# A change to a kernel

A Trainium2 kernel in raw Bass. Each change is traced through the code before it is run; then its result is given, and at the end why.

## The inputs

From the reference program:

~~~python
D_MODEL = 1024
BATCH = 1
SEQ = 256
DEPTH = 2
DEC_BATCH = 8
DEC_SEQ = 16
PAST_LEN = 512
CHUNK = 64
Q_BLOCK = 128
HEAD_DIM = 64
H_SB = 6
H_FOX = 6
H_DSA = 6
MIX_W = 6 * 64
IDX_HEADS = 4
IDX_DIM = 64
TOPK_MAX = 256
N_BRANCH = 3
D_FF = 2816
ROPE_THETA = 10000.0
EPS = 1e-6
FFN_RES = 0.5
N_MOD = 9
N_NORM = 6
SPLIT_SIZES = (3 * MIX_W, 3 * MIX_W, H_FOX, 3 * MIX_W, IDX_HEADS * IDX_DIM, IDX_DIM, IDX_HEADS, N_BRANCH * D_MODEL)
N_IN = 9 * MIX_W + H_FOX + IDX_HEADS * IDX_DIM + IDX_DIM + IDX_HEADS + N_BRANCH * D_MODEL
kernel_name = 'hybrid_streaming_sb_fox_dsa_step'
_drawn_inputs = setup_inputs
def setup_inputs(seed: int = 0) -> dict:
    key = jax.random.key(seed)
    ks = jax.random.split(key, 21)
    def nrm(k, shape):
        return jax.random.normal(k, shape, dtype=jnp.float32)
    kv_sb = (DEPTH, DEC_BATCH, PAST_LEN, H_SB, HEAD_DIM)
    kv_fox = (DEPTH, DEC_BATCH, PAST_LEN, H_FOX, HEAD_DIM)
    kv_dsa = (DEPTH, DEC_BATCH, PAST_LEN, H_DSA, HEAD_DIM)
    return {
        'x_prompt': nrm(ks[0], (BATCH, SEQ, D_MODEL)),
        'x_sample': nrm(ks[1], (DEC_BATCH, DEC_SEQ, D_MODEL)),
        'cache_sb_k': nrm(ks[2], kv_sb),
        'cache_sb_v': nrm(ks[3], kv_sb),
        'cache_fox_k': nrm(ks[4], kv_fox),
        'cache_fox_v': nrm(ks[5], kv_fox),
        'cache_fox_logf': jax.nn.log_sigmoid(1.0 + 0.5 * nrm(ks[6], (DEPTH, DEC_BATCH, PAST_LEN, H_FOX))),
        'cache_dsa_k': nrm(ks[7], kv_dsa),
        'cache_dsa_v': nrm(ks[8], kv_dsa),
        'cache_dsa_kidx': nrm(ks[9], (DEPTH, DEC_BATCH, PAST_LEN, IDX_DIM)),
        'c_prompt': nrm(ks[10], (BATCH, D_MODEL)),
        'c_sample': nrm(ks[11], (DEC_BATCH, D_MODEL)),
        'norm_g': 1.0 + 0.05 * nrm(ks[12], (DEPTH, N_NORM, D_MODEL)),
        'w_ada': nrm(ks[13], (DEPTH, D_MODEL, N_MOD * D_MODEL)) * (0.5 * D_MODEL ** -0.5),
        'b_ada': 0.02 * nrm(ks[14], (DEPTH, N_MOD * D_MODEL)),
        'ffn_w_in': nrm(ks[15], (DEPTH, 2, D_MODEL, 2 * D_FF)) * D_MODEL ** -0.5,
        'ffn_w_out': nrm(ks[16], (DEPTH, 2, D_FF, D_MODEL)) * D_FF ** -0.5,
        'w_in': nrm(ks[17], (DEPTH, D_MODEL, N_IN)) * D_MODEL ** -0.5,
        'b_forget': 1.0 + 0.1 * nrm(ks[18], (DEPTH, H_FOX)),
        'w_branch': nrm(ks[19], (DEPTH, N_BRANCH, MIX_W, D_MODEL)) * MIX_W ** -0.5,
        'w_out': nrm(ks[20], (DEPTH, D_MODEL, D_MODEL)) * D_MODEL ** -0.5,
    }
def setup_inputs(seed=0):
    import zlib
    import numpy as np
    out = dict(_drawn_inputs(seed))
    spreads = {}
    factors = {}
    for name, (base, spread) in spreads.items():
        noise = np.random.default_rng([zlib.crc32(name.encode()), seed]).standard_normal(out[name].shape)
        drawn = base * np.exp(spread * noise) if base else spread * noise
        out[name] = __import__('jax').numpy.asarray(drawn.astype(out[name].dtype))
    for name, factor in factors.items():
        out[name] = (out[name] * factor).astype(out[name].dtype)
    return out
~~~

## The kernel

This version passes the check below. Parts that the changes do not touch are left out, as marked.

~~~python
import concourse.bass as bass
from concourse import mybir
from contextlib import ExitStack, contextmanager
ALU = mybir.AluOpType
ACT = mybir.ActivationFunctionType
AXX = mybir.AxisListType.X
F32 = mybir.dt.float32
P = 128
D = 1024
KD = D // P
NPROMPT = 256
NB = 8
NT = 16
NSAMPLE = NB * NT
T = NPROMPT + NSAMPLE
TT = T // P
DEPTH = 2
PAST = 512
KEYS = PAST + NT
PC = PAST // P
NH = 6
HD = 64
NPAIR = NH // 2
MIX = NH * HD
NBR = 3
SB, FOX, DSA = range(NBR)
IH = 4
FF = 2816
NFF = FF // P
NC = 9
NMOD = 9
EPS = 1e-6
SCALE = HD ** -0.5
TOPK_P = NPROMPT // 4
TOPK_S = KEYS // 4
NEG = -1e30
TAKEN = -3e38
COL_QKV = [0, 3 * MIX, 6 * MIX + NH]
COL_F = 6 * MIX
COL_IDX = 9 * MIX + NH
NIDX = IH * HD + HD + IH
COL_GATE = COL_IDX + NIDX
GATE_FIRST = [0, 1, 2]
GATE_INDEX = [3, 4, 5]
# ... lines 45 to 53 stand in the diff
N_ADA, N_ADA_FIRST = 18, 4
PAIRS = NFF
PLAIN, AHEAD = 2, 2
PLAIN_BANK = (4, 1)
SEVENS = PAIRS - PLAIN
KF = NFF // 2
SLAB = [(0, 6), (6, 5)]
SEVEN_OUT = 3
ADA_PAIR = {(0, 0): (4, 7, 10, 13, 16, 19), (0, 1): (5, 9, 13, 17), (1, 0): (4, 7, 10, 13, 16, 19), (1, 1): ()}
ADA_BASE = {(0, 0): N_ADA_FIRST, (0, 1): N_ADA, (1, 0): N_ADA + N_ADA_FIRST, (1, 1): 2 * N_ADA}
ADA_TILE, ADA_UNIT = (4, 8), range(6)
N_ADA_PROJ = len(ADA_TILE) + len(ADA_UNIT)
COEF_NORM, COEF_GAIN = (1, 2, 3, 4, 5, 6), (2, 3, 3, 5, 6, 6)
R_IN = [0, 0]
R_OUT = [R_IN[0] + N_IN - 1, 0]
R_PROJ = R_OUT[0] + N_OUT
R_GATE = R_PROJ + N_PROJ
R_BRANCH = R_GATE + N_GATE - 1
R_WOUT = R_BRANCH + N_BRANCH
R_IN[1] = R_WOUT + N_WOUT
R_OUT[1] = R_IN[1] + N_IN - 1
RINGS = R_OUT[1] + N_OUT
PROJ = [6, 7, 9, 8, 0, 1, 2, 3, 4, 5]
PLAIN_PROJ = 3
SEVEN_PROJ = N_PROJ - PLAIN_PROJ
PROJ_ORDER = [(0, 0), (1, 0), (0, 1), (0, 2), (1, 1), (1, 2), (2, 0), (2, 1), (2, 2)]
PTILES = len(PROJ_ORDER)
HALF = T // 2
GROUP = [slice(0, HALF), slice(HALF, T)]
PROMPT_PART = [slice(0, HALF), slice(HALF, NPROMPT)]
UNIT = 4
NU = NB * NPAIR // UNIT
NSTEP = NU * NBR
NCACHE = NB * NBR
KBUF, VBUF = 3, 4
def unit_groups(s):
    return [(s // NU * NB + g // NPAIR, g % NPAIR) for g in range(s % NU * UNIT, s % NU * UNIT + UNIT)]
def unit_spans(s):
    out, i = [], 0
    while i < UNIT:
        n, a = unit_groups(s)[i]
        k = min(NPAIR - a, UNIT - i)
        out.append((i, i + k, n % NB, a))
        i += k
    return out
def last_part(s):
    before = [u for u in GATE_UNIT if u < s]
    return GATE_UNIT[max(before)] if before else None
def last_unit(n):
    return divmod(NPAIR * n + NPAIR - 1, UNIT)
assert TOPK_P % 8 == 0 and TOPK_S // 8 == 2 * NB
def program(nc, t):
    with ExitStack() as ctx:
        def sb(name, width):
            return ctx.enter_context(nc.sbuf_tensor(name, [P, width], F32))
        def sem(name):
            return ctx.enter_context(nc.semaphore(name))
        X = sb("X", KD * T)[:, :].rearrange("p (k t) -> p k t", k=KD)
        HR = sb("H", KD * T)
        H = HR[:, :].rearrange("p (k t) -> p k t", k=KD)
        BIG = sb("BIG", 24 * T)
        QR = sb("QR", 12960)
        RING = sb("RING", 2 * 4096)
        QKTR = sb("QKT", NBR * 2 * NPAIR * NPROMPT)
        QKT = QKTR[:, :].rearrange("p (r i a t) -> p r i a t", r=NBR, i=2, a=NPAIR)
        QBLKR = sb("QBLK", NBR * NPAIR * NB * 32)
        QBLK = QBLKR[:, :].rearrange(
            "p (r a b c) -> p r a b c", r=NBR, a=NPAIR, b=NB)
        OTR = sb("OT", NBR * NPAIR * T)
        OT = OTR[:, :].rearrange("p (g t) -> p g t", t=T)
        MOD = [sb(f"MOD{l}", NMOD * KD * NC)[:, :].rearrange("p (m c) -> p m c", c=NC) for l in range(DEPTH)]
        BG = [sb(f"BG{l}", 120) for l in range(DEPTH)]
        MASKR = sb("MASKS", 3 * 2 * NPROMPT)
# ... lines 127 to 208 left out
        KC = QKTR[:, 0:KBUF * PC * MIX].rearrange("p (s c w) -> p s c w", s=KBUF, c=PC)
# ... lines 210 to 224 left out
        PS = ctx.enter_context(nc.psum_tensor("PS", [P, 8, 512], F32))
# ... lines 226 to 228 left out
        def sems(name):
            return [sem(f"{name}_{g}") for g in "ab"]
# ... lines 231 to 268 left out
        k_full = [sem(f"k_full{i}") for i in range(KBUF)]
# ... lines 270 to 272 left out
        kt_ready, kt_free = sem("kt_ready"), sem("kt_free")
# ... lines 274 to 304 left out
        def _(sp):
# ... lines 306 to 400 left out
                    sp.wait_ge(y_ready[1], b * KD + KD)
                load_in(l, f, 2)
            load_first_in(0, 0)
            sp.dma_start(MASKS, t["k_masks"]).then_inc(in_k, 16)
            sp.dma_start(ROPE, t["k_rope"]).then_inc(in_k, 16)
            sp.dma_start(OWN[:, :], t["k_own"]).then_inc(in_k, 16)
            sp.dma_start(MSB[:, :], t["k_msb"]).then_inc(in_k, 16)
            sp.dma_start(MFOX[:, :], t["k_mfox"]).then_inc(in_k, 16)
            for l in range(DEPTH):
                sp.dma_start(BF[:, l * NH:(l + 1) * NH], t["b_forget"][l:l + 1, :].to_broadcast([P, NH])).then_inc(in_k, 16)
            for l in range(DEPTH):
                first_two_in(l, 0)
                swiglu_weights(l, 0)
                w = t["w_in"][l].rearrange("(k p) n -> p k n", p=P)
                for i in range(N_PROJ):
                    r = R_PROJ + i
                    if i == 0:
                        sp.wait_ge(half_used, l * 8 + 4)
                    elif i == 1:
                        sp.wait_ge(y_ready[1], 3 * l * KD + KD)
                    elif i <= 4:
                        sp.wait_ge(p_ready, l * PTILES + (4, 6, 9)[i - 2])
                    else:
                        sp.wait_ge(p2_ready, l * SEVEN_PROJ + i - 4)
                    kind = PROJ[i]
                    if kind < 9:
                        load(l, r, by_k(l, r, w, COL_QKV[kind // 3] + (kind % 3) * MIX, MIX))
                    else:
                        d = ring(l, r, KD, NIDX + NH)
                        load(l, r, [(d[:, :, 0:NIDX], w[:, :, COL_IDX:COL_IDX + NIDX]),
                                    (d[:, :, NIDX:NIDX + NH], w[:, :, COL_F:COL_F + NH])])
                    if i in (1, 2):
                        proj_ada(l, i - 1)
                    elif i >= 4:
                        proj_ada(l, i - 2)
                    if i == 4:
                        for c in range(PC):
                            sp.dma_start(LFC[:, c * 48:c * 48 + 48].rearrange("p (b h) -> p b h", b=NB),
                                         t["cache_fox_logf"][l][:, c * P:c * P + P, :].rearrange("b p h -> p b h")).then_inc(gc_full, 16)
                        for c in range(PC):
                            sp.dma_start(KIC[:, c, :].rearrange("p (b d) -> p b d", b=NB),
                                         t["cache_dsa_kidx"][l][:, c * P:c * P + P, :].rearrange("b p d -> p b d")).then_inc(ki_full, 16)
                    if i == 7:
                        sp.wait_ge(nf_stored, l * 16 + 16)
                        for b in range(NB):
                            sp.dma_start(GS[b * NH:(b + 1) * NH, PAST:KEYS],
                                         t["o_fox_logf_s"][l, b].rearrange("t h -> h t"),
                                         allow_slow_non_contiguous=True).then_inc(gn_full, 16)
                    if i == 9:
                        sp.wait_ge(g_ready, l * 2 + 2)
                        sp.dma_start(g_p, RSTD[0:NH, 0:NPROMPT]).then_inc(g_stored, 16)
                        sp.dma_start(g_s.rearrange("(g t) k -> g t k", t=NT),
                                     GX[0:48, :][:, None, :].to_broadcast([48, NT, KEYS])).then_inc(gs_stored, 16)
                def gates(g):
                    r = R_GATE + g - 1
                    if g <= 2:
                        sp.wait_ge(p2_ready, l * SEVEN_PROJ + SEVEN_PROJ - 2 + g)
                    else:
                        sp.wait_ge(gate_ready, l * 24 + 3 * (g - 1))
                    load(l, r, by_k(l, r, w, COL_GATE + g * MIX, MIX))
                for g in range(1, 4):
                    gates(g)
                sp.wait_ge(g_stored, l * 16 + 16)
                sp.wait_ge(gs_stored, l * 16 + 16)
                sp.wait_ge(is_done, l + 1)
                sp.dma_start(GB, g_p.rearrange("(o h) k -> o h k", o=1).to_broadcast([P, NH, NPROMPT])).then_inc(gb_full, 16)
                gates(4)
                gates(5)
                sp.wait_ge(stored, l * 208 + 208)
                settle(sp)
                sp.wait_ge(s_ready, l * 6 + 6)
                settle(sp)
                def load_keys(n):
# ... lines 474 to 481 stand in the diff
                for n in range(KBUF):
                    load_keys(n)
                gates(6)
                for s in range(-2, NSTEP):
                    for n in range(KBUF, NCACHE):
                        if last_unit(n - KBUF)[0] == s + 2:
                            load_keys(n)
                    if s == -1:
                        gates(7)
                    if s == max(ROUND_S):
                        sp.wait_ge(msk_ready, l * 3 + 3)
                        for b in range(NB):
                            sp.dma_start(m_s[b * NH * NT:(b + 1) * NH * NT, :].rearrange("(h t) k -> t h k", t=NT),
                                         WKS[b * NT:(b + 1) * NT, :][:, None, :].to_broadcast([NT, NH, KEYS])).then_inc(msk_stored, 16)
                w = t["w_branch"][l].rearrange("n (k p) d -> p (n k) d", p=P)
                for i in range(N_BRANCH):
                    r = R_BRANCH + i
                    if i < 2:
                        sp.wait_ge(gate_ready, l * 24 + 21 + 3 * i)
                        sp.wait_ge(msk_stored, (l + 1) * NB * 16)
                    else:
                        sp.wait_ge(br_ready, l * 24 + 6 * (i - 1))
                    load(l, r, by_k(l, r, w, i * 256, 256, k=9))
                w = t["w_out"][l].rearrange("(k p) n -> p k n", p=P)
                for i in range(N_WOUT):
                    r = R_WOUT + i
                    sp.wait_ge(br_ready, l * 24 + 18 + 6 * i)
                    load(l, r, by_k(l, r, w, i * 512, 512))
                load_first_in(l, 1)
                if l + 1 < DEPTH:
                    sp.dma_start(MASKS, t["k_masks"]).then_inc(in_k, 16)
                first_two_in(l, 1)
                swiglu_weights(l, 1)
        @block.tensor
        def _(pe):
            def full(l, r):
                n = l * RINGS + r
                pe.wait_ge(slot_full[n % 2], 32 * (n // 2 + 1))
            pe.wait_ge(in_x, 32)
            pe.wait_ge(in_id, 16)
            for g in range(6):
                pe.wait_ge(xt_free, g + 1)
                for j in range(4):
                    k, tt = 4 * (g % 2) + j, g // 2
                    mm = pe.transpose(PS[:, g % 2, j * P:(j + 1) * P],
                                      qr(tt * 1024 + k * P, P), IDENT[:, :])
                mm.then_inc(xt_ready, 1)
            pe.wait_ge(c_ready, 1)
            for k in range(KD):
                mm = pe.transpose(PS[:, 2, k * NC:(k + 1) * NC], BIG[0:NC, 3 * D + k * P:3 * D + (k + 1) * P], IDENT[0:NC, 0:NC])
            mm.then_inc(ct_ready, 1)
            pe.wait_ge(c_silu, 1)
            def sums(q, g):
                for k in range(KD):
                    j = k % 4
                    pe.wait_ge(sq_ready[g], 8 * q + k + 1)
                    mm = pe.matmul(PS[32 * j:32 * j + 32, 6 + g, 0:HALF], ONES[:, :], SQ[:, k, GROUP[g]], start=(k < 4), stop=(k >= 4))
                mm.then_inc(sums_ready[g], 1)
            def mean(q, g):
                pe.wait_ge(sums_copied[g], q + 1)
                pe.matmul(PS[:, 6 + g, 0:HALF], MEAN[:, :], VAR[:, GROUP[g]], start=True, stop=True).then_inc(ms_ready[g], 1)
            def ada_unit(w, bank=6, col=0):
                for k in range(KD):
                    for j in range(4):
                        mm = pe.matmul(PS[32 * j:32 * j + 32, bank, col:col + P], CT[:, k, :], w[:, k, j * P:(j + 1) * P],
                                       start=(k == 0), stop=(k == KD - 1))
                mm.then_inc(acc_ready, 1)
            def ada_turned(a, bank=7):
                pe.wait_ge(ar_ready, a + 1)
                pe.wait_ge(mod_free, a + 1)
                pe.transpose(PS[:, bank, 0:P], AR[:, :], IDENT[:, :]).then_inc(mod_ready, 1)
            def ada_in_turn(a):
                pe.wait_ge(ada_full, 32 * (a - N_ADA_FIRST + 1))
# ... lines 555 to 746 left out
            for l in range(DEPTH):
# ... lines 748 to 903 left out
                    mm.then_inc(is_ready, 1)
                def prompt_scores(it):
                    r, qt = it // 2, it % 2
                    if it:
                        pe.wait_ge(z_taken, l * 6 + it)
                    for h in range(NH):
                        s = slice(64 * (h % 2), 64 * (h % 2) + 64)
                        mm = pe.matmul(PS[:, 2 * (h % 2) + h // 4, (h // 2 % 2) * 256:(h // 2 % 2) * 256 + 256],
                                       QKT[s, r, 0, h // 2, qt * P:(qt + 1) * P], QKT[s, r, 1, h // 2, :],
                                       start=True, stop=True)
                    mm.then_inc(s_ready, 1)
                pe.wait_ge(it_free, l * 8 + 10)
                for h in range(IH):
                    if h >= 2:
                        pe.wait_ge(relu_ready, l * 6 + 1)
                        gate_tile(GATE_SCORE[h - 2], h - 2, 0)
                        pe.wait_ge(relu_ready, l * 6 + (h + 1))
                    for half in range(2):
                        for bp in range(4):
                            mm = pe.matmul(PS[32 * bp:32 * bp + 32, 4 + 2 * (h % 2) + half, 0:264], QIP[:, h, bp, :],
                                           KIT[:, bp, half * 264:(half + 1) * 264], start=True, stop=True)
                    mm.then_inc(is_ready, 1)
                pe.wait_ge(gate_taken, l * 24 + GATE_SCORE[-1] + 1)
                prompt_scores(0)
                pe.wait_ge(relu_ready, l * 6 + 5)
                gate_tile(GATE_PROMPT[0][0], 4, 0)
                prompt_scores(1)
                pe.wait_ge(relu_ready, l * 6 + 6)
                for i, n in enumerate(GATE_PROMPT[0][1:]):
                    gate_tile(n, 4 + i, (n, 0)[i])
                pe.wait_ge(gate_taken, l * 24 + GATE_PROMPT[0][-1] + 1)
                for it in range(6):
                    r = it // 2
                    pe.wait_ge(p_done, l * 6 + (it + 1))
                    for g in range(3):
                        n = 3 * it + g
                        if n >= 2:
                            pe.wait_ge(pt_copied, l * 18 + (n - 1))
                        for j in range(4):
                            mm = pe.transpose(PS[:, 5 + n % 2, j * P:(j + 1) * P],
                                              EP[:, 2 * g + j // 2, (j % 2) * P:(j % 2 + 1) * P], IDENT[:, :])
                        mm.then_inc(pt_ready, 1)
                    if it + 2 < 6:
                        prompt_scores(it + 2)
                    if it:
                        pe.wait_ge(po_copied, l * 6 + it)
                    pe.wait_ge(pt_copied, l * 18 + (3 * it + 3))
                    for h in range(NH):
                        for kt in range(2):
                            mm = pe.matmul(PS[64 * (h % 2):64 * (h % 2) + 64, 7, (h // 2) * P:(h // 2 + 1) * P],
                                           VT[:, r, kt, h * HD:(h + 1) * HD],
                                           PTP[:, (h % 2) * NPAIR + h // 2, kt, :],
                                           start=(kt == 0), stop=(kt == 1))
                    mm.then_inc(pv_out, 1)
                    if it == 4:
                        pe.wait_ge(gate_taken, l * 24 + GATE_PROMPT[4][0] + 1)
                    if it + 1 < 6:
                        for i, n in enumerate(GATE_PROMPT[it + 1]):
                            gate_tile(n, 4 + i, GATE_PROMPT[it][-1] + 1)
                        if len(GATE_PROMPT[it + 1]) > 1:
                            pe.wait_ge(gate_taken, l * 24 + GATE_PROMPT[it + 1][-1] + 1)
                pe.wait_ge(po_copied, l * 6 + 6)
                def turn_group(s, i, bank):
                    n, a = unit_groups(s)[i]
                    pe.wait_ge(k_full[n % KBUF], l * (NCACHE // KBUF * 16) + 16 * (n // KBUF + 1))
                    for c in range(PC):
                        mm = pe.transpose(PS[:, bank, c * P:(c + 1) * P], KC[:, n % KBUF, c, a * P:(a + 1) * P], IDENT[:, :])
                    return mm
                def part_copied(s):
                    if last_part(s):
                        n, half = last_part(s)
                        if half:
                            pe.wait_ge(gate_taken, l * 24 + n + 1)
# ... lines 977 to 984 stand in the diff
                    for i in range(3):
                        mm = turn_group(s, i, i)
                    mm.then_inc(kt_ready, 1)
                def gate_part(s):
                    n, half = GATE_UNIT[s]
                    r = R_GATE + n // 3 - 1
# ... lines 991 to 998 stand in the diff
                                       start=(k == 0), stop=(k == KD - 1))
                    mm.then_inc(gate_ready if half else half_ready, 1)
                def scores(s):
                    pe.wait_ge(kt_free, 3 * (l * NSTEP + s) + 4)
                    if l or s:
                        pe.wait_ge(sz_taken, l * NSTEP + s)
                    if s >= 2:
                        pe.wait_ge(sn_copied, l * NSTEP + s - 1)
                    for half in range(2):
                        for i, (n, a) in enumerate(unit_groups(s)):
                            mm = pe.matmul(PS[32 * i:32 * i + 32, 4 + half, 0:264], QBLK[:, n // NB, a, n % NB, :],
                                           KT[s % 2][:, i, half * 264:(half + 1) * 264], start=True, stop=True)
                    mm.then_inc(ss_ready, 1)
                def values(s):
                    for n in sorted({n for n, _ in unit_groups(s)}):
                        pe.wait_ge(v_full[n % VBUF], l * (NCACHE // VBUF * 32) + 32 * (n // VBUF + 1))
                    pe.wait_ge(ou_ready, l * NSTEP + s + 1)
                    if l or s:
                        pe.wait_ge(o_free, l * NSTEP + s)
                    pe.wait_ge(st_copied, l * NSTEP + s + 1)
                    pe.wait_ge(sn_copied, l * NSTEP + s + 1)
                    for c in range(PC + 1):
                        k = P if c < PC else NT
                        for i, (n, a) in enumerate(unit_groups(s)):
                            v = VC[n % VBUF][:, c, a * P:(a + 1) * P] if c < PC else VN[n % VBUF][0:NT, a * P:(a + 1) * P]
                            mm = pe.matmul(PS[32 * i:32 * i + 32, 7, 0:P], PTS[0:k, c, i * 32:(i + 1) * 32], v,
                                           start=(c == 0), stop=(c == PC))
                    mm.then_inc(pv_ready, 1)
                def output(s):
                    pe.wait_ge(ou_ready, l * NSTEP + s + 2)
                    settle(pe)
                    pe.matmul(PS[:, 7, P:P + UNIT * NT], OU[s % 2], OWN_ROW, start=True, stop=True).then_inc(o_ready, 1)
                def turn_probs(s):
                    if s < NU:
                        pe.wait_ge(ps_ready, l * NU + s + 1)
                    else:
                        pe.wait_ge(es_ready, l * NSTEP + s + 1)
                    if s:
                        pe.wait_ge(st_copied, l * NSTEP + s)
                    for c in range(PC):
                        mm = pe.transpose(PS[:, 6, c * P:(c + 1) * P], ES[s % 2][:, c * P:(c + 1) * P], IDENT[:, :])
                    mm.then_inc(st_ready, 1)
                def turn_new_probs(s):
                    if s + 1 < NSTEP:
                        pe.wait_ge(sz_taken, l * NSTEP + s + 2)
                    pe.transpose(PS[0:NT, 4, 3 * P:4 * P], ES[s % 2][:, PAST:KEYS], IDENT[:, :]).then_inc(st_ready, 1)
                def step(s):
                    if s < NSTEP:
                        scores(s)
                    if 2 <= s:
                        values(s - 2)
                    if s >= 3:
                        output(s - 3)
# ... lines 1052 to 1067 stand in the diff
                output(NSTEP - 1)
                pe.wait_ge(o_free, l * NSTEP + NSTEP + 1)
                for i in range(N_BRANCH):
                    full(l, R_BRANCH + i)
                    w = ring(l, R_BRANCH + i, 9, 256)
                    for m in range(2):
                        for n in range(NBR):
                            pe.wait_ge(br_free, l * 24 + (6 * i + 3 * m + n + 1))
                            for k in range(NPAIR):
                                mm = pe.matmul(PS[:, n, 0:T], w[:, 3 * n + k, m * P:(m + 1) * P], OT[:, 3 * n + k, :],
                                               start=(k == 0), stop=(k == NPAIR - 1))
                            mm.then_inc(br_ready, 1)
                b = 3 * l + 1
                pe.wait_ge(br_free, l * 24 + 27)
                for m in range(KD):
                    r = R_WOUT + m // 4
                    if m % 4 == 0:
                        full(l, r)
                    w = ring(l, r, KD, 512)
                    pe.wait_ge(y_free[0], 8 * b + m + 1)
                    for k in range(KD):
                        if m == 0:
                            pe.wait_ge(mg_ready, l * 8 + k + 1)
                        mm = pe.matmul(PS[:, m % 2, 0:HALF], w[:, k, (m % 4) * P:(m % 4 + 1) * P], MG[:, k, GROUP[0]],
                                       start=(k == 0), stop=(k == KD - 1))
                    mm.then_inc(y_ready[0], 1)
                for m in range(KD):
                    w = ring(l, R_WOUT + m // 4, KD, 512)
                    if m >= 4:
                        pe.wait_ge(y_free[1], 8 * b + m - 1)
                    for k in range(KD):
                        mm = pe.matmul(PS[:, 2 + (m + 2) % 4, 0:HALF], w[:, k, (m % 4) * P:(m % 4 + 1) * P], MG[:, k, GROUP[1]],
                                       start=(k == 0), stop=(k == KD - 1))
                        if m == 0 and k == 4:
                            sums(2 * b + 1, 0)
                        if m == 1 and k == 2:
                            mean(2 * b + 1, 0)
                        if m == 4 and k == 2:
                            sums(2 * b + 2, 0)
                        if m == 5 and k == 0:
                            mean(2 * b + 2, 0)
                    mm.then_inc(y_ready[1], 1)
                swiglu_in(l, 1)
                swiglu_out(l, 1)
            def turned_out(tt):
                for g in range(2):
                    n = 2 * tt + g
                    pe.wait_ge(xt_free, 6 + n + 1)
                    for j in range(4):
                        k = 4 * g + j
                        mm = pe.transpose(PS[:, g, j * P:(j + 1) * P], X[:, k, tt * P:(tt + 1) * P], IDENT[:, :])
                    mm.then_inc(xt_ready, 1)
            pe.wait_ge(y_free[0], 8 * 5 + 10)
            pe.wait_ge(x_ready[0], 56)
            turned_out(0)
            sums(11, 1)
            mean(11, 1)
            pe.wait_ge(x_ready[1], 56)
            turned_out(1)
            turned_out(2)
        @block.scalar
        def _(act):
            begin, link = chained(act, ach)
            A = nc.scalar.activation
            act.wait_ge(in_c, 32)
            A(BIG[0:NC, D:2 * D], BIG[0:NC, 0:D], ACT.Sigmoid).then_inc(c_act, 1)
            for g in range(6):
                act.wait_ge(xt_ready, g + 1)
                ins = A(X[:, 4 * (g % 2):4 * (g % 2) + 4, (g // 2) * P:(g // 2 + 1) * P],
                        PS[:, g % 2, :].rearrange("p (k t) -> p k t", k=4), ACT.Copy)
                ins.then_inc(xt_free, 1)
            act.wait_ge(xt_free, 2 + 6)
            act.sem_inc(x_turned, 1)
# ... lines 1141 to 1227 left out
            for l in range(DEPTH):
# ... lines 1229 to 1345 left out
                    begin()
                    link(A(QIT[:, :, tt * P:(tt + 1) * P], PS[:, 5 + tt, 0:2 * P].rearrange("p (a t) -> p a t", a=2), ACT.Copy))
                    A(KITP[:, tt * P:(tt + 1) * P], PS[:, 5 + tt, 2 * P:3 * P], ACT.Copy).then_inc(it_free, 1)
                take_gate(GATE_INDEX[1], 1)
                act.wait_ge(it_ready, l * 8 + 3)
                begin()
                for par in range(2):
                    s = slice(64 * par, 64 * par + 64)
                    for h in range(IH):
                        dst = QIP[s, h, :, NT * par:NT * par + NT]
                        src = PS[s, 5, h * P:(h + 1) * P].rearrange("p (i z t) -> p i z t", z=2, t=NT)[:, :, par, :]
                        ins = A(dst, src, ACT.Copy)
                        if par == 0 or h < IH - 1:
                            link(ins)
                ins.then_inc(it_free, 1)
                act.wait_ge(it_ready, l * 8 + 4)
                begin()
                src = PS[:, 6, 0:P].rearrange("p (i z t) -> p i z t", z=2, t=NT)
                link(A(KIT[0:64, :, PAST:KEYS], src[0:64, :, 0, :], ACT.Copy))
                A(KIT[64:128, :, PAST:KEYS], src[64:128, :, 1, :], ACT.Copy).then_inc(it_free, 1)
                take_gate(GATE_INDEX[2], 2)
                for bp in range(4):
                    act.wait_ge(it_ready, l * 8 + (5 + bp))
                    A(KIT[:, bp, 0:PAST], PS[:, 5 + bp % 2, :], ACT.Copy).then_inc(it_free, 1)
                act.wait_ge(g_stored, l * 16 + 16)
                act.wait_ge(gs_stored, l * 16 + 16)
                for n in range(6):
                    act.wait_ge(is_ready, l * 6 + (n + 1))
                    act.wait_ge(relu_free, l * 6 + (n + 1))
                    if n < 2:
                        A(RL.rearrange("p (h k) -> p h k", h=IH), PS[:, 2 * n:2 * n + 2, :].rearrange("p b (h k) -> p (b h) k", h=2),
                          ACT.Relu, scale=1 / 16).then_inc(relu_ready, 1)
                    else:
                        A(RL[:, 0:KEYS].rearrange("p (s k) -> p s k", s=2), PS[:, 4 + 2 * (n % 2):6 + 2 * (n % 2), 0:264],
                          ACT.Relu, scale=1 / 16).then_inc(relu_ready, 1)
                        if n in (2, 4):
                            take_gate(GATE_SCORE[n // 2 - 1], n // 2 - 1)
                def exponentials(it):
                    r = it // 2
                    z = ZP[it % 2]
                    p = 24 * (it % 2)
                    begin()
                    act.wait_ge(z_ready, l * 6 + (it + 1))
                    if r == SB:
                        for i in range(2):
                            link(A(LP[:, i * NPAIR:(i + 1) * NPAIR, :], z[i], ACT.Sigmoid, scale=-1.0))
                        for i in range(2):
                            ins = A(EP[:, i * NPAIR:(i + 1) * NPAIR, :], z[i], ACT.Sigmoid)
                            if i == 0:
                                link(ins)
                    else:
                        for h in range(NH):
                            ins = A(EP[:, h, :], z[h // NPAIR][:, h % NPAIR, :], ACT.Exp, bias=ST[:, p + h:p + h + 1],
                                    accum_out=ST[:, p + 8 + h:p + 9 + h])
                            if h < NH - 1:
                                link(ins)
                    ins.then_inc(e_ready, 1)
                take_gate(GATE_PROMPT[0][0], 4)
                exponentials(0)
                for i, n in enumerate(GATE_PROMPT[0][1:]):
                    take_gate(n, 4 + i)
                for it in range(6):
                    r = it // 2
                    for g in range(3):
                        act.wait_ge(pt_ready, l * 18 + (3 * it + g + 1))
                        A(PTP[:, 2 * g:2 * g + 2, :, :], PS[:, 5 + (3 * it + g) % 2, :].rearrange("p (h k q) -> p h k q", h=2, k=2),
                          ACT.Copy).then_inc(pt_copied, 1)
                    if it + 1 < 6:
                        exponentials(it + 1)
                    act.wait_ge(pv_out, l * 6 + (it + 1))
                    A(OT[:, 3 * r:3 * r + 3, (it % 2) * P:(it % 2 + 1) * P],
                      PS[:, 7, 0:MIX].rearrange("p (a q) -> p a q", a=NPAIR), ACT.Copy).then_inc(po_copied, 1)
                    if it + 1 < 6:
# ... lines 1419 to 1429 stand in the diff
                    n, half = GATE_UNIT[s]
                    if half:
                        act.wait_ge(gate_ready, l * 24 + n + 1)
                    else:
                        act.wait_ge(half_ready, l * GATE_HALVES + n - GATE_FIRST_UNIT)
                    A(G[:, n, GROUP[half]], PS[:, 3, 0:HALF], ACT.Copy).then_inc(gate_taken if half else half_taken, 1)
                def step(s):
                    e = ES[s % 2]
                    p = s % 4
                    if s < NSTEP:
                        begin()
                        act.wait_ge(zs_ready, l * NSTEP + s + 3)
                        if s < NU:
                            link(A(LS, ZS, ACT.Sigmoid, scale=-1.0))
                            A(e, ZS, ACT.Sigmoid).then_inc(es_ready, 1)
                        else:
                            A(e, ZS, ACT.Exp, bias=ST[:, p:p + 1], accum_out=ST[:, 8 + p:9 + p]).then_inc(es_ready, 1)
                    if PROBS_ACT and 1 <= s <= NU:
                        act.wait_ge(st_ready, 2 * (l * NSTEP + s - 1) + 1)
# ... lines 1449 to 1465 stand in the diff
                for m in range(KD):
                    g = G[:, m::KD, :]
                    A(g, g, ACT.Sigmoid).then_inc(gate_open, 1)
                b = 3 * l + 1
                nc.scalar.preload_act_table_set("natural_log_exp_and_others")
                act.wait_ge(coef_ready, COEF_GAIN[b])
                for m in range(KD):
                    take_y(b, m, 0)
                rstd(2 * b + 1, 0)
                take_y(b, 0, 1)
                take_y(b, 1, 1)
                squares_of_x(b + 1, 0, range(4))
                take_y(b, 2, 1)
                squares_of_x(b + 1, 0, range(4, KD))
                take_y(b, 3, 1)
                rstd(2 * b + 2, 0)
                take_y(b, 4, 1)
                modulate_prompt(b + 1, 0, range(4))
                take_y(b, 5, 1)
                modulate_prompt(b + 1, 0, range(4, KD))
                take_y(b, 6, 1)
                take_y(b, 7, 1)
                take_rest(b)
                swiglu_in(l, 1)
                take_ffn(l, 1)
                if l + 1 < DEPTH:
                    take_rest(b + 1)
            def taken_out(tt):
                for g in range(2):
                    n = 2 * tt + g
                    act.wait_ge(xt_ready, 6 + n + 1)
                    A(YOUT[:, tt * D + g * 512:tt * D + g * 512 + 512], PS[:, g, :], ACT.Copy).then_inc(xt_free, 1)
                act.wait_ge(xt_free, 8 + 2 * tt + 2)
                if tt < 2:
                    act.dma_start(t["o_y_p"][0, tt * P:(tt + 1) * P, :], YOUT[:, tt * D:(tt + 1) * D]).then_inc(out_stored, 16)
                else:
                    act.dma_start(t["o_y_s"].rearrange("b t d -> (b t) d"), YOUT[:, tt * D:(tt + 1) * D]).then_inc(out_stored, 16)
            taken_out(0)
            rstd(11, 1)
            taken_out(1)
            taken_out(2)
            act.wait_ge(out_stored, 48)
        @block.gpsimd
        def _(pool):
            for l in range(DEPTH):
                def load_values(n):
                    r, b = divmod(n, NB)
                    cv = t[("cache_sb_v", "cache_fox_v", "cache_dsa_v")[r]]
                    pool.dma_start(VC[n % VBUF], cv[l, b].rearrange("(c p) h d -> p c (h d)", p=P)).then_inc(v_full[n % VBUF], 16)
                def load_new_values(n):
                    r, b = divmod(n, NB)
                    nv = t[("o_sb_v_s", "o_fox_v_s", "o_dsa_v_s")[r]]
                    pool.dma_start(VN[n % VBUF][0:NT, :], nv[l, b].rearrange("t h d -> t (h d)")).then_inc(v_full[n % VBUF], 16)
                def load_bias(s):
                    if s < NU + 2:
                        pool.wait_ge(zs_ready, l * NSTEP + s + 1)
                    else:
                        pool.wait_ge(bx_free, l * 2 * NU + s - NU - 1)
                    if s == NU + 1:
                        pool.wait_ge(ps_ready, (l + 1) * NU)
                    settle(pool)
                    rows = (g_s, m_s)[s // NU - FOX]
                    pool.dma_start(BX[s % 2], rows[s % NU * P:(s % NU + 1) * P, :]).then_inc(bx_full[s % 2], 16)
                pool.wait_ge(p_done, l * 6 + 2)
                load_values(0)
                pool.wait_ge(z_taken, l * 6 + 4)
                load_values(1)
                pool.wait_ge(po_copied, l * 6 + 6)
                pool.wait_ge(stored, l * 208 + 208)
                load_new_values(0)
                load_new_values(1)
                for n in range(2, VBUF):
                    load_values(n)
                    load_new_values(n)
                for s in range(NSTEP):
# ... lines 1541 to 1545 left out
                    for n in range(VBUF, NCACHE):
                        if last_unit(n - VBUF)[0] == s - 1:
# ... lines 1548 to 1552 left out
        def _(dve):
            begin, link = chained(dve, vch)
            V = nc.vector
            for s, n in ((xt_free, 2), (gu_free, 3), (y_free[0], 2), (y_free[1], 2), (mod_free, 1), (bg_free, 1), (p_free, 3), (qk_free, 2),
                         (it_free, 2), (relu_free, 1), (o_free, 1), (kt_free, 1), (pv_ready, 2), (ou_ready, 1), (br_free, 3),
# ... lines 1558 to 1820 left out
            def choose(qt, rounds):
                for _ in range(rounds):
# ... lines 1823 to 1840 left out
            for l in range(DEPTH):
# ... lines 1842 to 2044 left out
                def step(s):
# ... lines 2046 to 2074 left out
                    if s in ROUND_S:
                        choose_some(sum(n for i, n in ROUND_S.items() if i < s), ROUND_S[s])
                    if s == max(ROUND_S):
# ... lines 2078 to 2131 left out
def kernel(**inputs):
# ... lines 2133 to 2143 left out
    return tuple(r.results[0][n] for n, _ in _OUTS)
~~~

## The check

Each version is built for the chip and then run in the instruction-level simulator with its race detector on. The run must end, and the outputs must be finite and agree with the reference within bounds. A version can fail by a data race, a semaphore race, a deadlock, NaN or inf, wrong values, a read of memory that it has not written, or a refusal by the build. The simulator fills memory that was never written with NaN and refuses most reads of bytes that still belong to an earlier tile.

## Change 1, to the kernel above

~~~diff
--- before.py
+++ after.py
@@ -45,9 +45,9 @@
 GATE_SCORE = [6, 7]
 GATE_PROMPT = [[8, 9, 10], [11, 12], [13], [14], [15], [16]]
 GATE_FIRST_UNIT = 17
-GATE_UNIT = {u: (18 + i // 2, i % 2) for i, u in enumerate((0, 1, 2, 4, 5, 7, 9, 11, 13, 15, 17, 18))}
+GATE_UNIT = {u: (18 + i // 2, i % 2) for i, u in enumerate((0, 1, 3, 4, 6, 7, 9, 10, 12, 13, 15, 16))}
 ROUND_P = {0: 2, 2: 3, 3: 3}
-ROUND_S = {0: 1, 1: 2, 2: 2, 4: 2, 5: 2, 6: 1, 7: 3, 8: 1, 9: 3}
+ROUND_S = {0: 2, 1: 2, 3: 2, 4: 2, 5: 1, 6: 3, 7: 3, 9: 2}
 GATE_HALVES = len(GATE_UNIT) // 2
 PROBS_ACT = True
 N_IN, N_OUT, N_PROJ, N_GATE, N_BRANCH, N_WOUT = 11, 8, 10, 8, 4, 2
@@ -474,8 +474,8 @@
                     r, b = divmod(n, NB)
                     ck = t[("cache_sb_k", "cache_fox_k", "cache_dsa_k")[r]]
                     if n >= KBUF:
-                        u, _ = last_unit(n - KBUF)
-                        sp.wait_ge(kt_ready, 2 * (l * NSTEP + u) + 2)
+                        u, i = last_unit(n - KBUF)
+                        sp.wait_ge(kt_ready, 2 * (l * NSTEP + u) + 1 + i // 3)
                         settle(sp)
                     sp.dma_start(KC[:, n % KBUF, :, :],
                                  ck[l, b].rearrange("(c p) h d -> p c (h d)", p=P)).then_inc(k_full[n % KBUF], 16)
@@ -977,8 +977,7 @@
                         else:
                             pe.wait_ge(half_taken, l * GATE_HALVES + n - GATE_FIRST_UNIT)
                 def turn_fourth(s):
-                    pe.wait_ge(kt_free, 3 * (l * NSTEP + s) + 1)
-                    part_copied(s - 2)
+                    part_copied(s - 1)
                     turn_group(s, 3, 3).then_inc(kt_ready, 1)
                 def turn_three(s):
                     pe.wait_ge(kt_free, 3 * (l * NSTEP + s) + 1)
@@ -991,8 +990,7 @@
                     if half == 0 and n % 3 == 0:
                         full(l, r)
                     part_copied(s)
-                    if s + 2 < NSTEP:
-                        pe.wait_ge(kt_free, 3 * (l * NSTEP + s + 2) + 2)
+                    pe.wait_ge(kt_free, 3 * (l * NSTEP + min(s + 2, NSTEP)) + 1)
                     w = ring(l, r, KD, MIX)
                     for k in range(KD):
                         mm = pe.matmul(PS[:, 3, 0:HALF], w[:, k, (n % 3) * P:(n % 3 + 1) * P], H[:, k, GROUP[half]],
@@ -1052,16 +1050,16 @@
                     if 1 <= s <= NSTEP:
                         turn_probs(s - 1)
                         turn_new_probs(s - 1)
-                    if s + 2 < NSTEP:
-                        turn_fourth(s + 2)
-                        turn_three(s + 2)
                     if s in GATE_UNIT:
                         gate_part(s)
+                    if s + 2 < NSTEP:
+                        turn_three(s + 2)
+                        turn_fourth(s + 2)
+                turn_three(0)
                 turn_fourth(0)
-                turn_three(0)
                 gate_tile(GATE_FIRST_UNIT, 4, GATE_FIRST_UNIT)
+                turn_three(1)
                 turn_fourth(1)
-                turn_three(1)
                 pe.wait_ge(gate_taken, l * 24 + GATE_FIRST_UNIT + 1)
                 for s in range(NSTEP + 2):
                     step(s)
@@ -1419,11 +1417,11 @@
                         for i, n in enumerate(GATE_PROMPT[it + 1]):
                             take_gate(n, (4, 5)[i])
                 def turned_fourth(s):
-                    act.wait_ge(kt_ready, 2 * (l * NSTEP + s) + 1)
+                    act.wait_ge(kt_ready, 2 * (l * NSTEP + s) + 2)
                     A(KT[s % 2][:, 3, 0:PAST], PS[:, 3, :], ACT.Copy).then_inc(kt_free, 1)
                 def turned_three(s):
                     g = s % NU * UNIT
-                    act.wait_ge(kt_ready, 2 * (l * NSTEP + s) + 2)
+                    act.wait_ge(kt_ready, 2 * (l * NSTEP + s) + 1)
                     A(KT[s % 2][:, 0:3, 0:PAST], PS[:, 0:3, :], ACT.Copy).then_inc(kt_free, 1)
                     A(KT[s % 2][:, :, PAST:KEYS], KNT[s // NU][:, g:g + UNIT, :], ACT.Copy).then_inc(kt_free, 1)
                 def take_part(s):
@@ -1449,17 +1447,17 @@
                         if s >= 2:
                             act.wait_ge(pv_ready, l * NSTEP + s + 1)
                         A(PTS[:, 0:PC, :], PS[:, 6, :].rearrange("p (c q) -> p c q", q=P), ACT.Copy).then_inc(st_copied, 1)
-                    if s + 2 < NSTEP:
-                        turned_fourth(s + 2)
-                        turned_three(s + 2)
                     if s in GATE_UNIT:
                         take_part(s)
+                    if s + 2 < NSTEP:
+                        turned_three(s + 2)
+                        turned_fourth(s + 2)
                 act.wait_ge(po_copied, l * 6 + 6)
+                turned_three(0)
                 turned_fourth(0)
-                turned_three(0)
                 take_gate(GATE_FIRST_UNIT, 4)
+                turned_three(1)
                 turned_fourth(1)
-                turned_three(1)
                 for s in range(NSTEP + 2):
                     step(s)
                 act.wait_ge(gate_taken, l * 24 + 24)
~~~

### Trace

1. Diff, in order.
 - `GATE_UNIT`: the twelve gate halves (n = 18..23) move to units 0,1,3,4,6,7,9,10,12,13,15,16.
 - `ROUND_S`: new split of the DVE rounds over steps.
 - `load_keys`: `kt_ready` threshold becomes `2u + 1 + i // 3`; it guards KC slots.
 - `turn_fourth`: drops its `kt_free` wait and uses `part_copied(s - 1)`; bank 3.
 - `gate_part`: `kt_free` threshold `3*min(s+2, NSTEP) + 1`; bank 3.
 - PE `step` and prologue: gate part, then three, then fourth.
 - ACT: `kt_ready` values swapped, same new order; KT, G, `kt_free`.

2. Constants. NU = 8*3/4 = 6, NSTEP = 18, and KC has 3 slots. `GATE_UNIT` has 12 entries, so GATE_HALVES stays 6. The last unit is 16 and steps run to 19, so all halves run. The old `ROUND_S` sum is 1+2+2+2+2+1+3+1+3 = 17; the new one is 2+2+2+2+1+3+3+2 = 17. The maximum key stays 9, so `if s == max(ROUND_S)` fires at the same step in SP and DVE. The start offsets passed to `choose_some` become 0,2,4,6,8,9,12,15. They are contiguous. The body of `choose_some` is left out.

3. `kt_ready` producers. `turn_three(s)` increments first, to 2s+1, and `turn_fourth(s)` second, to 2s+2 (l = 0). ACT `turned_three` waits 2s+1 and `turned_fourth` waits 2s+2. For s=0 that is 1 and 2; for s=17, 35 and 36. In layer 1 the base is 36, matching `2 * l * NSTEP`. All increments come from PE, whose matmuls complete in program order as the Trainium skill's TensorE page states, so a value identifies its producer.

4. `kt_free` producers. The DVE init gives 1. Per unit ACT adds three: copy of banks 0..2, the KNT copy, the fourth copy. After unit s the count is 3s+4. `scores(s)` waits 3s+4, so all of KT[s%2] is present. `turn_three(s)` waits 3s+1, so every copy of unit s-1 has finished, bank 3's included.

5. Does `turn_fourth` lose its protection by dropping the `kt_free` wait? It follows `turn_three(s)` on the same queue at every call site: prologue 0, prologue 1, and `step`. That wait covers bank 3's copy of unit s-1. For s=0 the previous bank 3 content is the prompt scores; the `kt_free` threshold there is 1 (55 in layer 1), and `po_copied >= 6` stands before the prologue as before.

6. Can `turn_fourth(s+2)` overwrite a gate half not yet taken? In step s it runs after `gate_part(s)`. Its guard is `part_copied(s + 1)`, and `last_part(s+1)` takes the greatest u < s+1, so unit s is included. Step 0: last part is (18, 0), wait `half_taken >= 1`. Step 1: (18, 1), wait `gate_taken >= 19`. Step 2: still (18, 1). Step 3: (19, 0), `half_taken >= 2`. Step 15: (23, 0), `half_taken >= 6`. Step 16 turns nothing. The prologue calls use `last_part(-1)` and `last_part(0)`, both None, and no part has been issued then. The guard is exact.

7. The converse: `gate_part(s)` writing bank 3 over the fourth transposes. The latest issued is `turn_fourth(s+1)`, from step s-1 or the prologue. The guard is 3(s+2)+1, meaning all copies through unit s+1. At s=0 that is 7: 1 plus six increments. At s=15, 52; at s=16, min(18,18) gives 55, the final total. The value is reached, and the earlier half is covered by `part_copied(s)`.

8. Deadlock between PE and ACT. PE `gate_part(s)` needs ACT's `turned_fourth(s+1)`, at the end of ACT step s-1, which needs PE's `turn_fourth(s+1)` from PE step s-1. ACT `take_part(s)` comes before `turned_three(s+2)`, while PE issues `gate_part(s)` before `turn_three(s+2)`: same order. `turn_fourth(s+2)` needs `take_part(s)`, which precedes every ACT wait on unit s+2. The ACT copy of probabilities waits for `turn_probs(s-1)`, ahead of `gate_part(s)` in PE. In the prologue both do three(0), fourth(0), gate 17, three(1), fourth(1). No cycle appears in the printed waits.

9. Overwriting KT. `turned_three(s+2)` writes KT[s%2], read by `scores(s)`. Its wait is on a PE transpose later in the queue than `scores(s)`, and the KNT copy and fourth copy follow it on ACT. Ordered.

10. KC slots. `last_unit(n)` gives (0,2),(1,1),(2,0),(2,3),(3,2),(4,1)... Load 3 (slot 0) waits 1: unit 0 groups 0..2 all read batch 0. Load 4 (slot 1) waits 3: batch 1 is read by (0,3),(1,0),(1,1), and value 3 follows fourth(0). Load 5 waits 5, after (2,0). Load 6 waits 2*2+1+1 = 6, since batch 3 ends at (2,3). The last, load 23, follows batch 20 at divmod(62,4) = (15,2), value 31. No slot is refilled while it is being read.

11. Does the earlier threshold cause a semaphore race on `k_full`? PE waits for batch n before each group, the last being within the half whose increment releases load n+3. So every wait for 16*(n//3+1) has passed before the next increment.

12. Could key loads starve PE? `turn_three(2)` needs batches 2 and 3; load 3 needs only value 1. `turn_fourth(3)` needs batch 5, released by value 5 from `turn_three(2)`. `turn_three(4)` needs batch 6, released by value 6. Each release precedes its need. At SP s=9 the keys up to n=18 are issued before the `msk_ready` wait, as before the change.

13. Gate weights. n=18 first reads g=6 at step 0, n=21 reads g=7 at step 9, both through `full`. `gates(7)` waits for `gate_ready` 18, reached by gate tile 17 in the prologue; SP gets there after load 4, whose threshold 3 PE can reach. ACT expects `half_ready` n-17 and `gate_ready` n+1; parts still go in n order. The branch loads still wait for 21 and 24 plus `msk_stored`.

14. G[:, n] is written at different steps: n=19 and 20 partly later, n=21 partly earlier, n=22 and 23 earlier. The definition of G and whatever may share its bytes are left out. The printed later readers wait `gate_taken` 24.

15. Weighing. The riskiest new access is the fourth transpose into bank 3 directly after a gate half; `part_copied(s - 1)` together with the wait in `turn_three` closes it. No fault follows from the printed lines. What remains is the hidden `choose_some` and G's placement. The forecast is a pass.

Verdict before the run: it passes the check (chance of passing: 86 in 100).

### Result

The version passed the check. It also gave the right result on a Trainium2 chip.

## Why change 1 passed

A near version failed with a data race:

~~~text
PsumBankConflict: PSUM bank conflict (core 0): PE WRITE(PS) and the earlier Activation READ(PS) both use PSUM bank 3, partitions 0-31, and nothing orders them: the earlier instruction is Activation instruction #461 and engine PE is only synchronized with Activation instructions through #458.
Prior Instruction I-13217 : ACT Activation wait:S[kt_ready]>=36 out=[dt.float32@QR_set+6192:[[12960, 128], [1, 512]]] in=[dt.float32@PS_set+1536:[[4096, 128], [1, 512]], 0, 1, 0] func=ActivationFunctionType.Copy  update:S[kt_free]++1
[cut]
~~~

From that version to this one:

~~~diff
--- before.py
+++ after.py
@@ -991,6 +991,5 @@
                         full(l, r)
                     part_copied(s)
-                    if s + 2 < NSTEP:
-                        pe.wait_ge(kt_free, 3 * (l * NSTEP + s + 2) + 1)
+                    pe.wait_ge(kt_free, 3 * (l * NSTEP + min(s + 2, NSTEP)) + 1)
                     w = ring(l, r, KD, MIX)
                     for k in range(KD):
~~~

The tightest place is the tail, where bank 3 serves both the fourth transpose and the gate halves. In step 15 PE issues `turn_fourth(17)` into bank 3 and ACT copies it out after `take_part(15)`. The new `GATE_UNIT` puts a half at unit 16, so `gate_part(16)` is the next PE write to bank 3. Its `part_copied(16)` covers only half (23, 0), which ACT took before that copy.

The near version guarded its wait with `if s + 2 < NSTEP`; at s = 16 that is 18 < 18, so no wait was made. Its message names the copy with `wait:S[kt_ready]>=36`, which is `turned_fourth(17)` in layer 0, Activation #461. PE was ordered only through #458, likely `take_part(15)`, with the two `turned_three` copies between. `min(s + 2, NSTEP)` gives 3*18 + 1 = 55, the count after unit 17's third copy.

The kernel before the change had the same `if`, but its late halves stood at units 17 and 18, behind `scores(17)`, which waits 3*17 + 4 = 55. The deciding rule is in the message and in the Trainium skill's page on PSUM: two engines must be ordered per bank and quadrant.

The trace in hindsight. The forecast was right. Step 7 decided it: at s = 16 the wait is 55, reached only when unit 17's fourth copy is done, which is what the near version lacked. Steps 2 and 14 left `choose_some` and the placement of `G` open because those lines are left out. The simulator pass settles both for the check, and the right result on the chip agrees with it. Step 15 named the fourth transpose after a gate half as riskiest; the near version broke in the converse direction, already closed in step 7.

To carry over. When work that shares a PSUM bank moves to other steps of a pipeline, recount its wait at the last trips, where an `if s + 2 < NSTEP` switches the wait off while the final copy out of that bank is still pending.
